# A change to a kernel

A Trainium2 kernel in raw Bass. Each change is traced through the code before it is run; then its result is given, and at the end why.

## The inputs

From the reference program:

~~~python
D_MODEL = 1024
BATCH = 1
SEQ = 1024
DEPTH = 1
DEC_BATCH = 8
DEC_SEQ = 8
PAST_LEN = 1024
PAGE_SIZE = 128
HEAD_DIM = 64
ATTN_GROUPS = ((128, 1), (512, 4), (2048, 16))
HEADS_PER_GROUP = 4
N_ATTN_HEADS = HEADS_PER_GROUP * len(ATTN_GROUPS)
ATTN_WIDTH = N_ATTN_HEADS * HEAD_DIM
ATTN_OUT_WIDTH = HEADS_PER_GROUP * HEAD_DIM
ROPE_THETA = 10000.0
SSD_D_INNER = D_MODEL
SSD_HEAD_DIM = 64
SSD_HEADS = SSD_D_INNER // SSD_HEAD_DIM
SSD_GROUPS = 2
SSD_HEADS_PER_GROUP = SSD_HEADS // SSD_GROUPS
SSD_STATE = 128
SSD_CONV = 4
SSD_CHUNK = 128
SSD_CONV_DIM = SSD_D_INNER + 2 * SSD_GROUPS * SSD_STATE
N_EXPERT_GROUPS = 4
EXPERTS_PER_GROUP = 8
N_EXPERTS = N_EXPERT_GROUPS * EXPERTS_PER_GROUP
TOP_K = 2
D_FF_EXPERT = 512
MOE_BLOCK = 128
NORM_EPS = 1e-6
IN_SPLITS = (ATTN_WIDTH, ATTN_WIDTH, ATTN_WIDTH, SSD_D_INNER, SSD_CONV_DIM, SSD_HEADS, D_MODEL, D_MODEL)
D_IN_PROJ = 6928
kernel_name = "hybrid_dilated_attn_ssd_hmoe_step"
~~~

The reference program's inputs, by name, type and shape:

~~~text
x_prompt: float32 [1, 1024, 1024]
x_sample: float32 [8, 8, 1024]
cache_kv_w128: float32 [1, 8, 128, 2, 4, 64]
cache_kv_w512: float32 [1, 8, 512, 2, 4, 64]
cache_kv_w2048: float32 [1, 8, 1024, 2, 4, 64]
state_conv: float32 [1, 8, 3, 1536]
state_ssm: float32 [1, 8, 16, 64, 128]
norm1_w: float32 [1, 1024]
w_in: float32 [1, 1024, 6928]
w_attn_br: float32 [1, 256, 1024]
w_ssd_br: float32 [1, 1024, 1024]
b_gate: float32 [1, 2, 1024]
w_out: float32 [1, 1024, 1024]
conv_w: float32 [1, 4, 1536]
conv_b: float32 [1, 1536]
dt_bias: float32 [1, 16]
A_log: float32 [1, 16]
D_skip: float32 [1, 16]
ssd_norm_w: float32 [1, 1024]
norm2_w: float32 [1, 1024]
w_router_coarse: float32 [1, 1024, 4]
b_router_coarse: float32 [1, 4]
w_router_fine: float32 [1, 1024, 32]
b_router_fine: float32 [1, 32]
w_expert_gate: float32 [1, 32, 1024, 512]
w_expert_up: float32 [1, 32, 1024, 512]
w_expert_down: float32 [1, 32, 512, 1024]
final_norm_w: float32 [1024]
~~~

## The kernel

This version passes the check below. Parts that the changes do not touch are left out, as marked.

~~~python
import concourse.bass as bass
from concourse import mybir
from contextlib import ExitStack, contextmanager
import numpy as np
f32 = mybir.dt.float32
bf16 = mybir.dt.bfloat16
f32r = mybir.dt.float32r
i32 = mybir.dt.int32
ALU = mybir.AluOpType
ACT = mybir.ActivationFunctionType
AX = mybir.AxisListType
ds = bass.ds
D = 1024
KT = D // 128
SEQ = 1024
NB, NT = 8, 8
SAMP = NB * NT
PAST = 1024
TILES = SEQ // 128 + 1
TOK = TILES * 128
HD = 64
HG = 4
GW = HG * HD
GROUPS = ((128, 1), (512, 4), (2048, 16))
AW = 3 * GW
DI = 1024
SH = 16
SN = 128
CONV = 4
XBC = DI + 4 * SN
ZOFF = 3 * AW
XOFF = ZOFF + DI
DTOFF = XOFF + XBC
GOFF = DTOFF + SH
NE = 32
FF = 512
NOVF = 16
# ... lines 38 to 40 left out
WCOL = 256
HIST = CONV - 1
TAIL = HIST * (1 + NB)
NCH = 384
# ... lines 45 to 47 left out
def one_pass(ap):
    return ap.bitcast(f32r)
def split(nc, dve, value, hi, lo):
    nc.vector.tensor_copy(one_pass(hi), value)
    dve.drain()
    nc.vector.tensor_tensor(one_pass(lo), value, hi, ALU.subtract)
    dve.drain()
def product(nc, out, pairs):
    n = len(pairs)
    for i, ((a_hi, a_lo), (b_hi, b_lo)) in enumerate(pairs):
        nc.tensor.matmul(out, one_pass(a_hi), one_pass(b_hi), start=(i == 0), stop=False)
        nc.tensor.matmul(out, one_pass(a_hi), one_pass(b_lo), start=False, stop=False)
# ... lines 60 to 72 stand in the diff
            return ctx.enter_context(nc.sbuf_tensor(f"a_{name}", shape, dt))
# ... lines 74 to 85 stand in the diff
        dtw = early[:, 7 * D + 512:7 * D + 512 + KT * SH].rearrange("p (k n) -> p k n", k=KT)
# ... lines 87 to 96 stand in the diff
        turned = ctx.enter_context(nc.psum_tensor("a_turned", [128, 2, KT, 128], f32))
# ... lines 98 to 113 stand in the diff
            return BLOCK_STEPS.index(i)
        def after_x(i):
            return i > 0 and PROJECT[i - 1][0] == "x"
        with nc.Block() as block:
            @block.sync
            def _(sp):
                def load_x(n):
                    if n >= 3:
# ... lines 122 to 150 stand in the diff
            def _(pool):
                nc.gpsimd.memset(xr[:, :, 0:HIST], 0.0).then_inc(s_zero, 1)
                for dst, src in ((dtw[:, :, :], w_in[:, :, DTOFF:DTOFF + SH]), (dt_bias[:, :], T["dt_bias"]),
                                 (conv_w[:, :, :], T["conv_w"]), (conv_b[:, :], T["conv_b"].rearrange("p a k -> p (a k)")),
                                 (a_log[:, :], T["A_log"])):
                    pool.dma_start(dst, src).then_inc(s_cw, 16)
                def move_cache(b):
                    for g, (window, _) in enumerate(GROUPS):
                        old = min(window, PAST)
                        keep = min(window, old + NT) - NT
                        pool.dma_start(T["s_kv"][g][0, b, 0:keep, :, :, :].rearrange("r a h d -> r (a h d)"),
                                       T["cache"][g][0, b, old - keep:old, :, :, :].rearrange("r a h d -> r (a h d)")
# ... lines 163 to 169 stand in the diff
                    if after_x(i):
                        for u in range(2):
                            n = 2 * PROJECT[i - 1][1] + u
                            pool.wait_ge(s_xt, n + 1)
                            pool.dma_start(T["xc_tm"][:, n * 128:(n + 1) * 128].rearrange("(t p) c -> p t c", p=128),
                                           xt[:, u, :, :]).then_inc(s_tst[u], 16)
                pool.dma_start(T["p_conv"][0, 0, :, :], tails[0:HIST, :]).then_inc(s_tst[0], 16)
                pool.dma_start(T["s_conv"][0].rearrange("b r c -> (b r) c"), tails[HIST:, :]).then_inc(s_tst[1], 16)
# ... lines 178 to 180 left out
            def _(dve):
                def scale_x(n):
# ... lines 183 to 186 left out
                    if n >= 3:
                        dve.wait_ge(s_turned, n - 2)
                    nc.vector.scalar_tensor_tensor(xn[:, u, :], x_in[:, u, :], ms[:, u, 1:2], w1b[:, :], ALU.mult, ALU.mult
                                                   ).then_inc(s_xn, 1)
                def low_x(n):
                    cols = slice(n * 128, (n + 1) * 128)
                    dve.wait_ge(s_xhi, n + 1)
# ... lines 194 to 206 stand in the diff
                    dve.drain()
                    nc.vector.tensor_scalar(da_cm, dt_cm[:, :], -1.0, None, ALU.mult)
                    dve.drain()
                    nc.vector.tensor_tensor(da_cm, dt_cm[:, :], da_cm, ALU.min).then_inc(s_dt, 1)
                    dve.wait_ge(s_dta, 2)
# ... lines 212 to 216 left out
                    for kind, dst in enumerate((T["dt_tm"], T["da_tm"])):
                        nc.vector.tensor_copy(dst[:, :, :], p_dt[:, kind * TILES * SH:(kind + 1) * TILES * SH].rearrange(
                            "p (t h) -> p t h", h=SH))
                    dve.drain()
                    nc.vector.memset(sums[:, :, REAL:], 0.0)
                    dve.drain()
                def convolve(n):
                    u = n % 2
                    dve.wait_ge(s_xr, n + 1)
                    dve.wait_ge(s_hist[u], (n // 2 + 1) * 16)
                    if n >= 2:
                        dve.wait_ge(s_cst[u], n // 2 * 16)
                        dve.wait_ge(s_pe, 3 * (n - 1))
                    sample = sums[:, u, SEQ:REAL].rearrange("p (b t) -> p b t", b=NB)
                    for k in range(CONV):
                        tap = conv_w[:, n, k:k + 1]
                        for dst, src in ((sums[:, u, 0:SEQ], xr[:, u, k:k + SEQ]), (sample, xs[:, u, :, k:k + NT])):
                            if k == 0:
                                last = nc.vector.tensor_scalar(dst, src, tap, conv_b[:, n:n + 1], ALU.mult, ALU.add)
                            else:
                                last = nc.vector.scalar_tensor_tensor(dst, src, tap, dst, ALU.mult, ALU.add)
                        if k < CONV - 1:
                            dve.drain()
                    last.then_inc(s_sums, 1)
                def take_turned(n):
                    u = n % 2
                    if n >= 2:
                        dve.wait_ge(s_tst[u], n // 2 * 16)
                    for f in range(3):
                        q = 3 * n + f
                        dve.wait_ge(s_pe, q + 1)
                        if f < 2:
                            nc.vector.tensor_copy(xt[:, u, 4 * f:4 * f + 4, :], pt[q % 2]).then_inc(s_ev, 1)
                        else:
                            nc.vector.tensor_copy(xt[:, u, 8, :], pt[q % 2][:, 0, :])
                            nc.vector.tensor_copy(tails[:, n * 128:(n + 1) * 128], pt[q % 2][0:TAIL, 1, :])
                            dve.drain()
                            dve.sem_inc(s_ev, 1)
                            dve.sem_inc(s_xt, 1)
# ... lines 256 to 258 left out
                split_block(0)
# ... lines 260 to 263 left out
                        scale_x(n + 2)
                dve.wait_ge(s_cw, 80)
                split(nc, dve, dtw[:, :, :], dtw_hi[:, :, :], dtw_lo[:, :, :])
                dve.sem_inc(s_dtw, 1)
                split_block(1)
# ... lines 269 to 285 stand in the diff
                    u = n % 3
                    act.wait_ge(s_x[u], (n // 3 + 1) * 16)
                    nc.scalar.activation(junk, x_in[:, u, :], ACT.Square, accum_out=ms[:, u, 0:1])
                    act.drain()
                    nc.scalar.activation(ms[:, u, 1:2], ms[:, u, 0:1], ACT.Sqrt, bias=eps[:, :], scale=1.0 / D).then_inc(s_std, 1)
                def high_x(n):
# ... lines 292 to 304 stand in the diff
                        q = FIRST_UNIT[i] + c
                        act.wait_ge(s_acc, q + 1)
                        nc.scalar.copy(dt_cm[:, c * NCH:(c + 1) * NCH], acc[q % NACC][0:SH, 0:NCH]).then_inc(s_out, 1)
                    act.drain()
                    act.sem_inc(s_dta, 1)
                def step_sizes_log():
                    act.wait_ge(s_cw, 80)
                    nc.scalar.activation(a_log[:, :], a_log[:, :], ACT.Exp)
                    act.wait_ge(s_dt, 1)
                    nc.scalar.activation(da_cm, da_cm, ACT.Exp)
                    act.drain()
                    nc.scalar.activation(da_cm, da_cm, ACT.Ln, bias=1.0)
                    act.drain()
                    act.sem_inc(s_dta, 1)
                def take_x(i, n):
                    u = n % 2
                    if n >= 2:
                        act.wait_ge(s_sums, n - 1)
                    for c, (t0, m) in enumerate(CHUNKS):
                        q = FIRST_UNIT[i] + len(CHUNKS) * u + c
                        act.wait_ge(s_acc, q + 1)
                        src, m = acc[q % NACC], min(m, SEQ - t0)
                        last = nc.scalar.copy(xr[:, u, HIST + t0:HIST + t0 + m], src[:, 0:m])
                        if c == len(CHUNKS) - 1:
                            new = src[:, m:m + SAMP].rearrange("p (b t) -> p b t", b=NB)
                            nc.scalar.copy(xs[:, u, :, HIST:], new)
                            if n >= 2:
                                act.wait_ge(s_pe, 3 * (n - 1))
                            nc.scalar.copy(tail[:, u, 0:HIST], src[:, m - HIST:m])
                            last = nc.scalar.copy(tail[:, u, HIST:].rearrange("p (b t) -> p b t", b=NB), new[:, :, NT - HIST:])
                        last.then_inc(s_out, 1)
                    act.drain()
                    act.sem_inc(s_xr, 1)
                def silu(n):
                    u = n % 2
                    act.wait_ge(s_sums, n + 1)
                    nc.scalar.activation(sums[:, u, :], sums[:, u, :], ACT.Silu).then_inc(s_xc, 1)
                    act.wait_ge(s_xc, n + 1)
                    act.dma_start(T["xc_cm"][n * 128:(n + 1) * 128, :], sums[:, u, :]).then_inc(s_cst[u], 16)
                act.wait_ge(s_row, 1)
                nc.scalar.copy(w1t[:, :], acc[0][0:KT, 0:128]).then_inc(s_row_bc, 1)
# ... lines 346 to 348 left out
                nc.scalar.copy(w1b[:, :], turned[:, 0, :, :].rearrange("p a b -> p (a b)")).then_inc(s_row_bc, 1)
# ... lines 350 to 352 left out
                    if n + 2 < TILES:
                        squares(n + 2)
                    if n >= 1:
                        store_tm(0, 0, n - 1)
                store_tm(0, 0, TILES - 1)
# ... lines 358 to 373 stand in the diff
                    act.wait_ge(s_cst[u], N_XB * 16)
            @block.tensor
            def _(pe):
                def turn(n):
                    pe.wait_ge(s_xn, n + 1)
                    if n >= 2:
                        pe.wait_ge(s_xlo, n - 1)
                    for k in range(KT):
                        last = nc.tensor.transpose(turned[:, n % 2, k, :], xn[:, n % 3, k * 128:(k + 1) * 128], ident[:, :])
                    last.then_inc(s_turned, 1)
                def free_acc(q):
                    if q >= NACC:
# ... lines 386 to 399 stand in the diff
                                                      for k in range(KT)]).then_inc(s_acc, 1)
                def turn_convolved(n):
                    u = n % 2
                    pe.wait_ge(s_xc, n + 1)
                    for f in range(3):
                        q = 3 * n + f
                        if q >= 2:
                            pe.wait_ge(s_ev, q - 1)
                        for t in range(4 * f, min(4 * f + 4, TILES)):
                            last = nc.tensor.transpose(pt[q % 2][:, t % 4, :], sums[:, u, t * 128:(t + 1) * 128], ident[:, :])
                        if f == 2:
                            last = nc.tensor.transpose(pt[q % 2][0:TAIL, 1, :], tail[:, u, :], ident[:, :])
                        last.then_inc(s_pe, 1)
                def turn_step_sizes():
                    pe.wait_ge(s_dt, 2)
                    for t in range(TILES):
                        for kind, src in ((0, dt_cm[:, :]), (1, da_cm)):
                            off = (kind * TILES + t) * SH
                            last = nc.tensor.transpose(p_dt[:, off:off + SH], src[:, t * 128:(t + 1) * 128], ident[0:SH, 0:SH])
                    last.then_inc(s_dtp, 1)
                pe.wait_ge(s_const, 32)
                nc.tensor.transpose(acc[0][0:KT, 0:128], w1c[:, :], ident[:, :]).then_inc(s_row, 1)
# ... lines 422 to 428 left out
                pe.wait_ge(s_split, 1)
# ... lines 430 to 434 left out
                for i, (kind, p) in enumerate(PROJECT):
                    if i == 0:
                        continue
                    if kind == "d":
                        pe.wait_ge(s_dtw, 1)
                        for c in range(3):
                            q, cols = FIRST_UNIT[i] + c, slice(c * NCH, (c + 1) * NCH)
# ... lines 442 to 459 stand in the diff
    return T["w_in"][0].rearrange("(k p) n -> p k n", p=128)[:, :, GOFF + n * 128:GOFF + n * 128 + 128]
def first_gate(T):
    return T["spare"].rearrange("p (k n) -> p k n", k=KT)
def first_z(T):
    return T["h0"][:, :, :, :].rearrange("p j b n -> p (j b n)")[:, 6144:8192].rearrange("p (k n) -> p k n", k=KT)
AHEAD_C, AHEAD_D, AHEAD_E, AHEAD_H, AHEAD_I = 16, 32, 48, 48 + 64, 48 + 64 + 16
class GateTiles:
    def __init__(self, nc, T, sem, ctx, tag, first, ahead, shared):
        def sb(name, shape):
            return ctx.enter_context(nc.sbuf_tensor(f"{tag}_{name}", shape, f32))
        self.nc, self.T, self.first, self.ahead = nc, T, first, ahead
        self.hi, self.lo = (sb(n, [128, 2, KT, 128]) for n in ("gate_w_hi", "gate_w_lo"))
        spare = first_gate(T)
        own = sb("gate_w", [128, 1 if shared else 2, KT, 128])
        self.raw = [spare, *(own[:, 0 if n % 2 and shared else n % 2, :, :] if n % 2 or not shared else spare
                             for n in range(1, GATE_TILES))]
        self.out = sb("gate_out", [128, len(CHUNKS), NCH])
        self.bias = sb("gate_bias", [128, 2 * KT])
        self.acc = [ctx.enter_context(nc.psum_tensor(f"{tag}_gate_acc{i}", [128, 512], f32)) for i in range(2)]
        self.s_w = [sem(f"{tag}_gate_w{u}") for u in range(2)]
        self.s_bias, self.s_split, self.s_acc, self.s_out = (sem(f"{tag}_gate_{n}") for n in ("bias", "split", "acc", "out"))
        self.s_stored = [sem(f"{tag}_gate_st{c}") for c in range(len(CHUNKS))]
    def load_bias(self, sp):
        sp.dma_start(self.bias[:, :], self.T["b_gate"].rearrange("p a k -> p (a k)")).then_inc(self.s_bias, 16)
    def load(self, sp, n):
        if n >= GATE_TILES:
            return
        if n >= 2:
            sp.wait_ge(self.s_split, n - 1)
        sp.dma_start(self.raw[n], gate_columns(self.T, self.first + n)).then_inc(self.s_w[n % 2], 16)
    def split(self, dve, n):
# ... lines 491 to 494 left out
        else:
            dve.wait_ge(self.s_w[n % 2], (n + 1) // 2 * 16)
        if n >= 2:
            dve.wait_ge(self.s_acc, len(CHUNKS) * (n - 1))
        hi, lo, raw = self.hi[:, n % 2, :, :], self.lo[:, n % 2, :, :], self.raw[n]
        if n == 0:
            self.nc.vector.memset(self.out[:, len(CHUNKS) - 1, :], 0.0)
        self.nc.vector.tensor_copy(one_pass(hi), raw)
        dve.drain()
        self.nc.vector.tensor_tensor(one_pass(lo), raw, hi, ALU.subtract).then_inc(self.s_split, 1)
    def multiply(self, pe, n, pieces):
        for p in pieces:
            c, part = divmod(p, len(PIECES))
            i, (t0, m) = n * len(CHUNKS) + c, CHUNKS[c]
            out = self.acc[i % 2][:, 0:m]
            if part == 0:
                pe.wait_ge(self.s_split, n + 1)
                if i >= 2:
                    pe.wait_ge(self.s_out, i - 1)
            for k in range(*PIECES[part]):
                w_hi, w_lo = (x[:, n % 2, k, :] for x in (self.hi, self.lo))
                x_hi, x_lo = (self.T[x][:, k, t0:t0 + m] for x in ("x_hi", "x_lo"))
                self.nc.tensor.matmul(out, one_pass(w_hi), one_pass(x_hi), start=(k == 0), stop=False)
                self.nc.tensor.matmul(out, one_pass(w_hi), one_pass(x_lo), start=False, stop=False)
                last = self.nc.tensor.matmul(out, one_pass(w_lo), one_pass(x_hi), start=False, stop=(k == KT - 1))
            if part == len(PIECES) - 1:
                last.then_inc(self.s_acc, 1)
    def store(self, act, n, c):
        i, m = n * len(CHUNKS) + c, CHUNKS[c][1]
        if i == 0:
            act.wait_ge(self.s_bias, 16)
        act.wait_ge(self.s_acc, i + 1)
        if n >= 1:
            act.wait_ge(self.s_stored[c], n * 16)
        self.nc.scalar.activation(self.out[:, c, 0:m], self.acc[i % 2][:, 0:m], ACT.Identity,
                                  bias=self.bias[:, self.first + n:self.first + n + 1]).then_inc(self.s_out, 1)
        act.wait_ge(self.s_out, i + 1)
# ... lines 532 to 536 left out
def phase_attention_prompt(nc, T, sem):
    with ExitStack() as ctx:
        def sb(name, shape, dt=f32):
            return ctx.enter_context(nc.sbuf_tensor(name, shape, dt))
        def pb(name, shape):
            return ctx.enter_context(nc.psum_tensor(name, shape, f32))
# ... lines 543 to 552 left out
        early = T["h0"][:, :, :, :].rearrange("p j b n -> p (j b n)")
        S = early[:, 0:3072].rearrange("p (g h k) -> p g h k", g=3, h=HG)
# ... lines 555 to 586 left out
        with nc.Block() as block:
            @block.sync
            def _(sp):
# ... lines 590 to 596 left out
                def work(t, u, j, more=True):
# ... lines 598 to 602 left out
                    for g in range(3):
                        for p0, n, r in rows(g, j, u):
                            c0 = 2 * AW + g * GW
                            sp.dma_start(v[p0:p0 + n, u, g, :], T["u_tm"][r, c0:c0 + GW]).then_inc(s_v[u][g], 16)
# ... lines 607 to 700 left out
            def _(act):
                for k in range(len(CHUNKS)):
                    gates.store(act, 0, k)
                for t in range(8):
# ... lines 705 to 728 left out
                    for g in range(3):
                        act.wait_ge(s_o, t * 3 + (g + 1))
                        nc.scalar.copy(out[:, u, g, 0:GW], p_o[:, 0:GW]).then_inc(s_oe, 1)
# ... lines 732 to 745 left out
            def _(pe):
# ... lines 747 to 764 left out
                def outputs(t, u, j, g, more):
# ... lines 766 to 784 left out
                    slots = (u,) if not wide else ((0, 1))
# ... lines 786 to 812 left out
class ZBlocks:
    def __init__(self, nc, T, sem, ctx, tag, raw):
        def sb(name, shape):
            return ctx.enter_context(nc.sbuf_tensor(f"{tag}_{name}", shape, f32))
        self.nc, self.T, self.raw = nc, T, raw
        self.hi, self.lo = (sb(n, [128, 2, KT, WCOL]) for n in ("z_w_hi", "z_w_lo"))
        self.out = sb("z_out", [128, 4, WCOL])
        self.acc = [ctx.enter_context(nc.psum_tensor(f"{tag}_z_acc{i}", [128, 512], f32)) for i in range(2)]
        self.s_w, self.s_split, self.s_acc, self.s_out = (sem(f"{tag}_z_{n}") for n in ("w", "split", "acc", "out"))
        self.s_stored = [sem(f"{tag}_z_st{i}") for i in range(4)]
    def load(self, sp, b):
        if b >= 1:
            sp.wait_ge(self.s_split, b + 1)
        k = slice(KT // 2 if b == 0 else 0, KT)
        sp.dma_start(self.raw[:, k, :], z_columns(self.T, b)[:, k, :]).then_inc(self.s_w, 16)
    def split(self, dve, b):
        for a, (k0, k1) in enumerate(Z_HALVES if b == 0 else ((0, KT),)):
            if b == 0 and a == 0:
                dve.wait_ge(self.T["s_ahead"], AHEAD_D)
            else:
                dve.wait_ge(self.s_w, (b + 1) * 16)
            if b >= 2:
                dve.wait_ge(self.s_acc, TILES * (b - 1))
            hi, lo = (x[:, b % 2, k0:k1, :] for x in (self.hi, self.lo))
            self.nc.vector.tensor_copy(one_pass(hi), self.raw[:, k0:k1, :])
            dve.drain()
            self.nc.vector.tensor_tensor(one_pass(lo), self.raw[:, k0:k1, :], hi, ALU.subtract).then_inc(self.s_split, 1)
    def multiply(self, pe, h):
# ... lines 841 to 843 left out
        if m == 0 and b == 0:
            pe.wait_ge(self.s_split, part + 1)
        if part == 0:
            if m == 0 and b >= 1:
                pe.wait_ge(self.s_split, b + 2)
            if i >= 2:
                pe.wait_ge(self.s_out, i - 1)
        for k in range(*Z_HALVES[part]):
            x_hi, x_lo = (self.T[x][:, k, rows] for x in ("x_hi", "x_lo"))
            w_hi, w_lo = (x[:, b % 2, k, :] for x in (self.hi, self.lo))
# ... lines 854 to 870 left out
def phase_attention_sample(nc, T, sem):
    with ExitStack() as ctx:
        def sb(name, shape, dt=f32):
            return ctx.enter_context(nc.sbuf_tensor(f"d_{name}", shape, dt))
        def pb(name, shape):
            return ctx.enter_context(nc.psum_tensor(f"d_{name}", shape, f32))
        def sm(name):
            return sem(f"d_{name}")
        CT = 9
        HB = NB // 2
        UNITS_K = 2 * CT
        NR, NK = 6, 3
# ... lines 883 to 890 left out
        early = T["h0"][:, :, :, :].rearrange("p j b n -> p (j b n)")
        raw = early[:, 0:NR * HB * GW].rearrange("p (s j c) -> p s j c", s=NR, j=HB)
# ... lines 893 to 906 left out
        s_top, s_wt, s_joined, s_turned, s_taken = (sm(n) for n in ("top", "wt", "joined", "turned", "taken"))
# ... lines 908 to 913 left out
        def place(c):
            return (0, 0) if c == 0 else (1 + (c - 1) // 4, (c - 1) % 4)
# ... lines 916 to 1066 left out
                    nc.vector.tensor_copy(T["ya_T"][:, :, t * 128:(t + 1) * 128], p_join[:, :, :]).then_inc(s_taken, 1)
# ... lines 1068 to 1294 left out
class DecayRows:
    def __init__(self, nc, sem, ctx, tag):
        def sb(name, shape, dt=bf16):
            return ctx.enter_context(nc.sbuf_tensor(f"{tag}_{name}", shape, dt))
# ... lines 1299 to 1322 left out
def phase_ssd_prompt(nc, T, sem):
    with ExitStack() as ctx:
        def sb(name, shape, dt=f32):
            return ctx.enter_context(nc.sbuf_tensor(f"e_{name}", shape, dt))
        def pb(name, shape):
            return ctx.enter_context(nc.psum_tensor(f"e_{name}", shape, f32))
        def sm(name):
            return sem(f"e_{name}")
# ... lines 1331 to 1360 left out
        s_x, s_xd, s_yd, s_yfree, s_st, s_ste, s_y, s_ho, s_hp, s_h0 = (
            sm(n) for n in ("x", "xd", "yd", "yfree", "st", "ste", "y", "ho", "hp", "h0"))
        s_out = [sm(f"out{u}") for u in range(2)]
# ... lines 1364 to 1372 left out
        with nc.Block() as block:
# ... lines 1374 to 1444 left out
            def _(dve):
                def sums(n):
# ... lines 1447 to 1655 left out
def phase_ssd_sample(nc, T, sem):
    with ExitStack() as ctx:
        def sb(name, shape, dt=f32):
            return ctx.enter_context(nc.sbuf_tensor(f"f_{name}", shape, dt))
        def pb(name, shape):
            return ctx.enter_context(nc.psum_tensor(f"f_{name}", shape, f32))
        def sm(name):
            return sem(f"f_{name}")
# ... lines 1664 to 1695 left out
        s_x, s_const, s_cols, s_z, s_zero = (sm(n) for n in ("x", "const", "cols", "z", "zero"))
# ... lines 1697 to 1699 left out
        s_B, s_C, s_yd, s_yo, s_y, s_st, s_h, s_hs, s_out = (
# ... lines 1701 to 1709 left out
        moved = T["s_ssm"][0].rearrange("b (j a) c n -> j (a c) b n", a=2)
# ... lines 1711 to 1903 left out
def phase_merge(nc, T, sem):
    with ExitStack() as ctx:
        def sb(name, shape, dt=f32):
            return ctx.enter_context(nc.sbuf_tensor(f"h_{name}", shape, dt))
        def sm(name):
            return sem(f"h_{name}")
        KA = GW // 128
# ... lines 1911 to 1914 left out
        w_hi, w_lo = sb("w_hi", [128, 2, KA + KT, 128]), sb("w_lo", [128, 2, KA + KT, 128])
# ... lines 1916 to 1920 left out
        s_in, s_w = [sm(f"in{u}") for u in range(4)], sm("w")
        s_sig = [sm(f"sig{i}") for i in range(3)]
        s_rms, s_rec, s_na, s_yh, s_wn, s_wh = (sm(n) for n in ("rms", "rec", "na", "yh", "wn", "wh"))
        s_n, s_t, s_hi, s_lo, s_ya, s_split, s_mm, s_ev, s_open, s_merged = (
# ... lines 1925 to 1934 left out
        with nc.Block() as block:
            @block.sync
            def _(sp):
# ... lines 1938 to 1941 left out
                def load_weights(j):
                    cols = slice(256 * j, 256 * j + 256)
# ... lines 1944 to 1972 left out
            def _(dve):
# ... lines 1974 to 2000 left out
                def attention(c):
                    t0, m = CHUNKS[c]
                    cols = slice(t0, t0 + m)
# ... lines 2004 to 2043 left out
            def _(act):
# ... lines 2045 to 2054 left out
                def attention_high(c):
                    cols = slice(CHUNKS[c][0], CHUNKS[c][0] + CHUNKS[c][1])
# ... lines 2057 to 2082 left out
            def _(pe):
# ... lines 2084 to 2096 left out
                def products(n, c):
                    u, q = n % 2, n * NC + c
                    t0, m = CHUNKS[c]
                    cols = slice(t0, t0 + m)
# ... lines 2101 to 2121 left out
def phase_out_router(nc, T, sem):
    with ExitStack() as ctx:
        def sb(name, shape, dt=f32):
            return ctx.enter_context(nc.sbuf_tensor(f"i_{name}", shape, dt))
        def sm(name):
            return sem(f"i_{name}")
        NR, NQ, QCOL, FIRST = 36, 4, D // 4, 3
# ... lines 2129 to 2139 left out
        s_x, s_st, s_hn_st = ([sm(f"{n}{u}") for u in range(3)] for n in ("x", "st", "hs"))
# ... lines 2141 to 2145 left out
        with nc.Block() as block:
# ... lines 2147 to 2171 left out
            def _(dve):
                nc.vector.memset(eps[:, :], EPS).then_inc(s_eps, 1)
                def split_m(t):
                    if t >= 3:
                        dve.wait_ge(s_mm, t - 2)
                    hi, lo = m_hi[:, :, t % 3, :], m_lo[:, :, t % 3, :]
# ... lines 2178 to 2222 left out
            def _(act):
# ... lines 2224 to 2238 left out
                def take_turned(n):
                    u = n % 3
                    act.wait_ge(s_n, n + 1)
                    act.dma_start(T["hn"][tile(n), :], hn[:, u, :]).then_inc(s_hn_st[u], 16)
                    for half in range(2):
                        act.wait_ge(s_t, 2 * n + half + 1)
                        nc.scalar.copy(hnT[:, 4 * half:4 * half + 4, :], p_t[:, :, :]).then_inc(s_te, 1)
# ... lines 2246 to 2325 left out
class ExpertBuffers:
    def __init__(self, nc, ctx, tag, n, weights):
        def sb(name, shape, dt=f32):
            return ctx.enter_context(nc.sbuf_tensor(f"{tag}_{name}", shape, dt))
        def pb(name, shape):
            return ctx.enter_context(nc.psum_tensor(f"{tag}_{name}", shape, f32))
# ... lines 2332 to 2343 left out
NRAW = 4
EARLY, AT_ONCE, LISTS = 6, 3, 4
WEIGHT = KT * FF
GATE, UP, DOWN = 0, 1, 2
WEIGHT_ORDER = [(GATE, 0), (UP, 0)] + [x for n in range(1, NE) for x in ((GATE, n), (UP, n), (DOWN, n - 1))] + [(DOWN, NE - 1)]
WEIGHT_PLACE = {x: c for c, x in enumerate(WEIGHT_ORDER)}
def expert_weight(T, c):
    kind, e = WEIGHT_ORDER[c]
    return T[("w_expert_gate", "w_expert_up", "w_expert_down")[kind]][0, e].rearrange("(p k) n -> p (k n)", p=128)
ROWS_IN_SLOT = WEIGHT // D
def last_rows(T, t, m):
    slot = (3 * NE - NRAW + t // ROWS_IN_SLOT) % NRAW
    return T["expert_raw"][:, slot, :].rearrange("p (t c) -> p t c", c=D)[:, t % ROWS_IN_SLOT:t % ROWS_IN_SLOT + m, :]
def phase_experts(nc, T, sem):
    with ExitStack() as ctx:
        def sb(name, shape, dt=f32):
            return ctx.enter_context(nc.sbuf_tensor(f"k_{name}", shape, dt))
        def pb(name, shape):
            return ctx.enter_context(nc.psum_tensor(f"k_{name}", shape, f32))
        def sm(name):
            return sem(f"k_{name}")
        raw = T["expert_raw"]
        KF = FF // 128
        w_hi, w_lo = sb("w_hi", [128, 3, WEIGHT]), sb("w_lo", [128, 3, WEIGHT])
        ident, ids = sb("ident", [128, 128]), sb("ids", [128, 2], i32)
        rows = sb("rows", [128, 2, D])
        x_hi, x_lo = sb("x_hi", [128, 2, KT, 128]), sb("x_lo", [128, 2, KT, 128])
# ... lines 2371 to 2376 left out
        before, upto, ones, iota = (raw[:, NRAW - 1, 128 * i:128 * (i + 1)] for i in range(4))
# ... lines 2378 to 2406 left out
        s_id, s_row, s_out = ([sm(f"{n}{u}") for u in range(2)] for n in ("id", "row", "out"))
# ... lines 2408 to 2413 left out
        with nc.Block() as block:
# ... lines 2415 to 2482 left out
            def _(act):
# ... lines 2484 to 2492 left out
                def silu(n):
                    act.wait_ge(s_gate, n + 1)
                    if n > 0:
                        act.wait_ge(s_hid, n)
                    nc.scalar.activation(act_g[:, :], p_g[n % 2][:, :], ACT.Silu).then_inc(s_silu, 1)
# ... lines 2498 to 2535 left out
            def _(dve):
# ... lines 2537 to 2601 left out
                def early(n):
# ... lines 2603 to 2640 left out
                        nc.vector.tensor_copy(T["slots"][:, :, k], slotf[:, k, :])
# ... lines 2642 to 2692 left out
            def _(pe):
                def turn(n):
# ... lines 2695 to 2697 left out
                    cols = rows[:, n % 2, :].rearrange("p (a k) -> p k a", k=KT)
# ... lines 2699 to 2701 left out
                def weighted(acc, kind, xs, k0, k1, width, c0):
                    pairs = []
                    for k in range(k0, k1):
                        cols = slice(k * width + c0, k * width + c0 + 512)
# ... lines 2706 to 2720 left out
                def turn_hidden(n):
# ... lines 2722 to 2724 left out
                    cols = hid[:, :].rearrange("p (a k) -> p k a", k=KF)
# ... lines 2726 to 2775 left out
def phase_overflow(nc, T, sem):
    with ExitStack() as ctx:
        B = ExpertBuffers(nc, ctx, "l", 1, ExpertWeights(nc, ctx, "l", 1))
        table = ctx.enter_context(nc.sbuf_tensor("l_table", [1, NOVF + 1], i32))
        def sm(name):
            return sem(f"l_{name}")
        s_seen = sm("seen")
        s_tab, s_id, s_row, s_w, s_xt, s_xe, s_gu, s_silu, s_hid, s_ht, s_hte, s_down, s_out, s_done = (
# ... lines 2784 to 2791 left out
        def blocks(eng, body):
            eng.wait_ge(s_tab, 32)
            count = eng.value_load(table[0:1, NOVF:NOVF + 1], min_val=0, max_val=NOVF)
            with eng.If(0 < count):
                with eng.Fori(0, NOVF) as k:
                    with eng.If(k < count):
                        body(k)
# ... lines 2799 to 2866 left out
def phase_combine(nc, T, sem):
    with ExitStack() as ctx:
        def sb(name, shape, dt=f32):
            return ctx.enter_context(nc.sbuf_tensor(f"m_{name}", shape, dt))
        def sm(name):
            return sem(f"m_{name}")
# ... lines 2873 to 3060 left out
def kernel(**inputs):
# ... lines 3062 to 3082 left out
    T = {}
    for name, a in arrays.items():
        kind = "ExternalInput"
        T[name.split("_", 1)[1]] = nc.dram_tensor(name, a.shape, _mybir.dt.from_np(a.dtype), kind=kind).ap()
    outs = output_shapes()
    for name, shape in outs:
        T[name] = nc.dram_tensor(f"out_{name}", shape, _mybir.dt.float32, kind="ExternalOutput").ap()
# ... lines 3090 to 3094 left out
~~~

## The check

Each version is built for the chip and then run in the instruction-level simulator with its race detector on. The run must end, and the outputs must be finite and agree with the reference within bounds. A version can fail by a data race, a semaphore race, a deadlock, NaN or inf, wrong values, a read of memory that it has not written, or a refusal by the build. The simulator fills memory that was never written with NaN and refuses most reads of bytes that still belong to an earlier tile.

## Change 1, to the kernel above

~~~diff
--- before.py
+++ after.py
@@ -60,13 +60,14 @@
         last = nc.tensor.matmul(out, one_pass(a_lo), one_pass(b_hi), start=False, stop=(i == n - 1))
     return last
 N_TM, N_XB = ZOFF // WCOL, XBC // WCOL
-PROJECT = ([("t", 0), ("d", 0), ("t", 1)] + [x for p in range(N_XB) for x in (("x", p), ("t", p + 2))]
-           + [("t", n) for n in range(N_XB + 2, N_TM)])
+PROJECT = [("t", 0), ("d", 0), ("x", 0), ("x", 1), ("x", 2), ("p", 1), ("x", 3), ("p", 3), ("x", 4), ("p", 5), ("x", 5), ("p", 7)]
 CHUNKS = [(0, 384), (384, 384), (768, 320)]
 REAL = SEQ + SAMP
-UNITS = {"t": TILES, "x": 2 * len(CHUNKS), "d": 3}
+UNITS = {"t": TILES, "p": TILES, "x": 2 * len(CHUNKS), "d": 3}
 FIRST_UNIT = [sum(UNITS[kind] for kind, _ in PROJECT[:i]) for i in range(len(PROJECT) + 1)]
-BLOCK_STEPS = [i for i, (kind, _) in enumerate(PROJECT) if kind != "d"]
+BLOCK_STEPS = [i for i, (kind, _) in enumerate(PROJECT) for _ in range({"d": 0, "p": 2}.get(kind, 1))]
+BLOCK_SLOTS = [0, 1, 0, 2, 0, 1, 2, 0, 1, 2, 0, 1, 2, 0, 1]
+BLOCK_RAW = [0, 0] + [1 + b % 3 for b in range(2, 15)]
 def phase_project(nc, T, sem):
     with ExitStack() as ctx:
         def sb(name, shape, dt=f32):
@@ -74,12 +75,14 @@
         def sm(name):
             return sem(f"a_{name}")
         NX = XBC // 128
-        NACC, NST = 4, 6
+        NACC, NST = 4, 3
         w_in = T["w_in"][0].rearrange("(k p) n -> p k n", p=128)
         x_hi, x_lo = T["x_hi"], T["x_lo"]
         early = T["h0"][:, :, :, :].rearrange("p j b n -> p (j b n)")
         x_in, xn = (early[:, i * 3 * D:(i + 1) * 3 * D].rearrange("p (u d) -> p u d", u=3) for i in range(2))
-        w, w_hi, w_lo = (sb(n, [128, 2, KT * WCOL]) for n in ("w", "w_hi", "w_lo"))
+        w = sb("w", [128, KT * WCOL])
+        w_hi, w_lo = (sb(n, [128, KT, 2, WCOL]) for n in ("w_hi", "w_lo"))
+        third_hi, third_lo = (sb(n, [128, KT, WCOL]) for n in ("third_hi", "third_lo"))
         ident, eps = T["eye"], sb("eps", [128, 1])
         w1c, w1t, w1b = sb("w1c", [128, KT]), sb("w1t", [KT, 128]), T["spare"]
         conv_w, conv_b = sb("conv_w", [128, NX, CONV]), sb("conv_b", [128, NX])
@@ -87,10 +90,10 @@
         dtw_hi, dtw_lo = (sb(n, [128, KT, SH]) for n in ("dtw_hi", "dtw_lo"))
         dt_bias, a_log, neg_a, dt_cm = sb("dt_bias", [SH, 1]), sb("a_log", [SH, 1]), sb("neg_a", [SH, 1]), sb("dt_cm", [SH, TOK])
         ms = sb("ms", [128, 3, 2])
-        o_tm = early[:, 6 * D:6 * D + NST * WCOL].rearrange("p (i n) -> p i n", i=NST)
+        o_tm = early[:, 6 * D:6 * D + NST * 2 * WCOL].rearrange("p (i n) -> p i n", i=NST)
         xr, xs = sb("xr", [128, 2, HIST + SEQ]), sb("xs", [128, 2, NB, HIST + NT])
         tail, tails = sb("tail", [128, 2, TAIL]), sb("tails", [TAIL, XBC])
-        sums, xt = sb("sums", [128, 2, TOK]), sb("xt", [128, 2, TILES, 128])
+        sums, xt = sb("sums", [128, 2, TOK]), T["ya_T"][:, :, :].rearrange("p j (t n) -> p j t n", n=128)
         da_cm = sums[0:SH, 1, :]
         junk = sums[:, 0, 0:D]
         acc = [ctx.enter_context(nc.psum_tensor(f"a_acc{i}", [128, 512], f32)) for i in range(NACC)]
@@ -98,16 +101,28 @@
         pt = [turned[:, i, 0:4, :] for i in range(2)]
         p_dt = turned[:, 1, 4:8, :].rearrange("p a b -> p (a b)")
         s_const, s_cw, s_eps, s_row, s_row_bc = sm("const"), sm("cw"), sm("eps"), sm("rowt"), sm("rowbc")
-        s_x, s_w = [sm(f"x{u}") for u in range(3)], [sm(f"w{u}") for u in range(2)]
+        s_x, s_w = [sm(f"x{u}") for u in range(3)], [sm(f"w{u}") for u in range(4)]
         s_std, s_xn, s_turned, s_xhi, s_xlo = (sm(n) for n in ("std", "xn", "turned", "xhi", "xlo"))
         s_split, s_acc, s_out, s_dtw, s_dt, s_dta, s_dtp, s_dte = (
             sm(n) for n in ("split", "acc", "out", "dtw", "dt", "dta", "dtp", "dte"))
         s_st = [sm(f"st{i}") for i in range(NST)]
         s_hist, s_cst, s_tst = ([sm(f"{n}{i}") for i in range(2)] for n in ("hist", "cst", "tst"))
         s_zero, s_xr, s_sums, s_xc, s_pe, s_ev, s_xt = (sm(n) for n in ("zero", "xr", "sums", "xc", "pe", "ev", "xt"))
-        n_tiles_stored = N_TM * TILES
-        def block_cols(kind, n):
-            return {"t": n * WCOL, "x": XOFF + n * WCOL}[kind]
+        n_tiles_stored = (1 + (N_TM - 1) // 2) * TILES
+        def raw_place(b):
+            i = BLOCK_RAW[b] - 1
+            return tm(early[:, i * KT * WCOL:(i + 1) * KT * WCOL] if i >= 0 else w)
+        def place(x, s):
+            if s == 2:
+                return (third_hi, third_lo)[x][:, :, :]
+            return (w_hi, w_lo)[x][:, :, s, :]
+        def blocks(i):
+            return [b for b, j in enumerate(BLOCK_STEPS) if j == i]
+        def last_in(slots, b):
+            return max([a for a in range(b) if slots[a] == slots[b]], default=None)
+        def block_cols(b):
+            kind, n = PROJECT[BLOCK_STEPS[b]]
+            return XOFF + n * WCOL if kind == "x" else (n + b - BLOCK_STEPS.index(BLOCK_STEPS[b])) * WCOL
         def tm(w):
             return w.rearrange("p (k n) -> p k n", n=WCOL)
         def block_of(i):
@@ -122,29 +137,34 @@
                         sp.wait_ge(s_xn, n - 2)
                     sp.dma_start(x_in[:, n % 3, :], T["x_all"][n * 128:(n + 1) * 128, :]).then_inc(s_x[n % 3], 16)
                 def load_w(b):
-                    if b >= 2:
-                        sp.wait_ge(s_split, b - 1)
-                    kind, n = PROJECT[BLOCK_STEPS[b]]
-                    c = block_cols(kind, n)
-                    sp.dma_start(tm(w[:, b % 2, :]), w_in[:, :, c:c + WCOL]).then_inc(s_w[b % 2], 16)
+                    a = last_in(BLOCK_RAW, b)
+                    if a is not None:
+                        sp.wait_ge(s_split, a + 1)
+                    elif BLOCK_RAW[b] > 0:
+                        sp.wait_ge(s_turned, TILES)
+                    c = block_cols(b)
+                    sp.dma_start(raw_place(b), w_in[:, :, c:c + WCOL]).then_inc(s_w[BLOCK_RAW[b]], 16)
+                def load_history(p):
+                    for u in range(2):
+                        n = 2 * p + u
+                        if n >= 2:
+                            sp.wait_ge(s_sums, n - 1)
+                        sp.dma_start(xs[:, u, :, 0:HIST], T["state_conv"][n * 128:(n + 1) * 128, :, :]).then_inc(s_hist[u], 16)
                 load_x(0)
                 sp.dma_start(ident[:, :], T["ident"]).then_inc(s_const, 16)
                 sp.dma_start(w1c[:, :], T["norm1_w"].rearrange("p a k -> p (a k)")).then_inc(s_const, 16)
                 load_w(0)
                 load_x(1)
                 load_x(2)
-                load_w(1)
                 for n in range(3, TILES):
                     load_x(n)
+                load_history(0)
+                load_w(1)
                 for b in range(2, len(BLOCK_STEPS)):
                     load_w(b)
                     kind, p = PROJECT[BLOCK_STEPS[b]]
                     if kind == "x":
-                        for u in range(2):
-                            n = 2 * p + u
-                            if n >= 2:
-                                sp.wait_ge(s_sums, n - 1)
-                            sp.dma_start(xs[:, u, :, 0:HIST], T["state_conv"][n * 128:(n + 1) * 128, :, :]).then_inc(s_hist[u], 16)
+                        load_history(p)
                 sp.wait_ge(s_xn, TILES)
                 sp.dma_start(first_gate(T), gate_columns(T, 0)).then_inc(T["s_ahead"], 16)
             @block.gpsimd
@@ -163,7 +183,7 @@
                                        ).then_inc(T["s_cache"], 16)
                 moved = 0
                 for i, (kind, p) in enumerate(PROJECT):
-                    if kind == "t" and i > 0 and moved < NB:
+                    if i >= 2 and moved < NB:
                         pool.wait_ge(s_split, block_of(i))
                         move_cache(moved)
                         moved += 1
@@ -194,13 +214,14 @@
                     nc.vector.tensor_tensor(one_pass(x_lo[:, :, cols]), turned[:, n % 2, :, :], x_hi[:, :, cols], ALU.subtract
                                             ).then_inc(s_xlo, 1)
                 def split_block(b):
-                    dve.wait_ge(s_w[b % 2], (b // 2 + 1) * 16)
-                    if b >= 2:
-                        dve.wait_ge(s_acc, FIRST_UNIT[BLOCK_STEPS[b - 2] + 1])
-                    nc.vector.tensor_copy(one_pass(w_hi[:, b % 2, :]), w[:, b % 2, :])
-                    dve.drain()
-                    nc.vector.tensor_tensor(one_pass(w_lo[:, b % 2, :]), w[:, b % 2, :], w_hi[:, b % 2, :], ALU.subtract
-                                            ).then_inc(s_split, 1)
+                    a = last_in(BLOCK_SLOTS, b)
+                    dve.wait_ge(s_w[BLOCK_RAW[b]], (BLOCK_RAW[:b].count(BLOCK_RAW[b]) + 1) * 16)
+                    if a is not None:
+                        dve.wait_ge(s_acc, FIRST_UNIT[BLOCK_STEPS[a] + 1])
+                    raw, hi, lo = raw_place(b), place(0, BLOCK_SLOTS[b]), place(1, BLOCK_SLOTS[b])
+                    nc.vector.tensor_copy(one_pass(hi), raw)
+                    dve.drain()
+                    nc.vector.tensor_tensor(one_pass(lo), raw, hi, ALU.subtract).then_inc(s_split, 1)
                 def step_sizes():
                     dve.wait_ge(s_dta, 1)
                     nc.vector.tensor_scalar(dt_cm[:, :], dt_cm[:, :], dt_bias[:, :], None, ALU.add)
@@ -269,17 +290,16 @@
                 for i, (kind, p) in enumerate(PROJECT):
                     if i == 0 or kind == "d":
                         continue
-                    if block_of(i) + 1 < len(BLOCK_STEPS):
-                        split_block(block_of(i) + 1)
+                    for b in blocks(i + 1):
+                        split_block(b)
                     if i == 2:
                         step_sizes()
                         dve.wait_ge(s_zero, 1)
-                    if kind == "x":
-                        convolve(2 * p)
-                        convolve(2 * p + 1)
-                    if after_x(i):
-                        take_turned(2 * PROJECT[i - 1][1])
-                        take_turned(2 * PROJECT[i - 1][1] + 1)
+                    for u in range(2):
+                        if after_x(i):
+                            take_turned(2 * PROJECT[i - 1][1] + u)
+                        if kind == "x":
+                            convolve(2 * p + u)
             @block.scalar
             def _(act):
                 def squares(n):
@@ -292,13 +312,14 @@
                     act.wait_ge(s_turned, n + 1)
                     nc.scalar.copy(one_pass(x_hi[:, :, n * 128:(n + 1) * 128]), turned[:, n % 2, :, :]).then_inc(s_xhi, 1)
                 def store_tm(i, n, m):
-                    q, j = FIRST_UNIT[i] + m, n * TILES + m
+                    q, j = FIRST_UNIT[i] + m, (n + 1) // 2 * TILES + m
+                    width = 2 * WCOL if n else WCOL
                     act.wait_ge(s_acc, q + 1)
                     if j >= NST:
                         act.wait_ge(s_st[j % NST], j // NST * 16)
-                    nc.scalar.copy(o_tm[:, j % NST, :], acc[q % NACC][:, 0:WCOL]).then_inc(s_out, 1)
+                    nc.scalar.copy(o_tm[:, j % NST, 0:width], acc[q % NACC][:, 0:width]).then_inc(s_out, 1)
                     act.wait_ge(s_out, q + 1)
-                    act.dma_start(T["u_tm"][m * 128:(m + 1) * 128, n * WCOL:(n + 1) * WCOL], o_tm[:, j % NST, :]
+                    act.dma_start(T["u_tm"][m * 128:(m + 1) * 128, n * WCOL:n * WCOL + width], o_tm[:, j % NST, 0:width]
                                   ).then_inc(s_st[j % NST], 16)
                 def step_sizes_in(i):
                     for c in range(3):
@@ -358,16 +379,18 @@
                 for i, (kind, p) in enumerate(PROJECT):
                     if kind == "d":
                         step_sizes_in(i)
-                    elif kind == "t" and i > 0:
+                    elif kind == "p":
                         for m in range(TILES):
                             store_tm(i, p, m)
-                            if i == 2 and m == 0:
-                                step_sizes_log()
-                            if after_x(i) and m in (0, 3):
-                                silu(2 * PROJECT[i - 1][1] + m // 3)
+                            if after_x(i) and m in (0, 2):
+                                silu(2 * PROJECT[i - 1][1] + m // 2)
                     elif kind == "x":
-                        take_x(i, 2 * p)
-                        take_x(i, 2 * p + 1)
+                        if i == 2:
+                            step_sizes_log()
+                        for u in range(2):
+                            if after_x(i):
+                                silu(2 * PROJECT[i - 1][1] + u)
+                            take_x(i, 2 * p + u)
                 for i in range(NST):
                     act.wait_ge(s_st[i], len(range(i, n_tiles_stored, NST)) * 16)
                 for u in range(2):
@@ -386,14 +409,14 @@
                         pe.wait_ge(s_out, q - NACC + 1)
                     return acc[q % NACC]
                 def unit_tm(i, m):
-                    slot, q = block_of(i) % 2, FIRST_UNIT[i] + m
-                    hi, lo = tm(w_hi[:, slot, :]), tm(w_lo[:, slot, :])
+                    count, q = len(blocks(i)), FIRST_UNIT[i] + m
                     cols = slice(m * 128, (m + 1) * 128)
-                    product(nc, free_acc(q)[:, 0:WCOL], [((x_hi[:, k, cols], x_lo[:, k, cols]), (hi[:, k, :], lo[:, k, :]))
-                                                         for k in range(KT)]).then_inc(s_acc, 1)
+                    hi, lo = (x[:, :, :, :].rearrange("p k s n -> p k (s n)")[:, :, 0:count * WCOL] for x in (w_hi, w_lo))
+                    product(nc, free_acc(q)[:, 0:count * WCOL], [((x_hi[:, k, cols], x_lo[:, k, cols]), (hi[:, k, :], lo[:, k, :]))
+                                                                 for k in range(KT)]).then_inc(s_acc, 1)
                 def unit_cm(i, u, c):
-                    slot, q = block_of(i) % 2, FIRST_UNIT[i] + len(CHUNKS) * u + c
-                    hi, lo = (tm(x[:, slot, :])[:, :, u * 128:(u + 1) * 128] for x in (w_hi, w_lo))
+                    slot, q = BLOCK_SLOTS[block_of(i)], FIRST_UNIT[i] + len(CHUNKS) * u + c
+                    hi, lo = (place(x, slot)[:, :, u * 128:(u + 1) * 128] for x in (0, 1))
                     t0, m = CHUNKS[c]
                     cols = slice(t0, t0 + m)
                     product(nc, free_acc(q)[:, 0:m], [((hi[:, k, :], lo[:, k, :]), (x_hi[:, k, cols], x_lo[:, k, cols]))
@@ -442,18 +465,20 @@
                             product(nc, free_acc(q)[0:SH, 0:NCH], [((dtw_hi[:, k, :], dtw_lo[:, k, :]), (x_hi[:, k, cols], x_lo[:, k, cols]))
                                                                    for k in range(KT)]).then_inc(s_acc, 1)
                         continue
-                    pe.wait_ge(s_split, block_of(i) + 1)
-                    if kind == "t":
+                    pe.wait_ge(s_split, blocks(i)[-1] + 1)
+                    if kind == "p":
                         for m in range(TILES):
                             unit_tm(i, m)
-                            if i == 2 and m == 4:
-                                turn_step_sizes()
-                            if after_x(i) and m in (2, 6):
+                            if after_x(i) and m in (1, 4):
                                 turn_convolved(2 * PROJECT[i - 1][1] + m // 4)
                     else:
                         for u in range(2):
                             for c in range(len(CHUNKS)):
                                 unit_cm(i, u, c)
+                            if i == 2 and u == 0:
+                                turn_step_sizes()
+                            if after_x(i):
+                                turn_convolved(2 * PROJECT[i - 1][1] + u)
 GATE_TILES = 8
 PIECES = ((0, 3), (3, 6), (6, KT))
 def gate_columns(T, n):
~~~

### Trace

1. Hunks in the diff's order.
 - `PROJECT`, `UNITS`, `BLOCK_STEPS`, `BLOCK_SLOTS`, `BLOCK_RAW`: new step order, paired "p" steps, operand slots and raw places.
 - Buffers: `NST` 6 to 3, `w` single, `w_hi`/`w_lo` as [KT, 2, WCOL], new `third_hi`/`third_lo`, `o_tm` 512 wide, `xt` on `T["ya_T"]`.
 - `s_w` four semaphores; helpers `raw_place`, `place`, `blocks`, `last_in`, `block_cols`.
 - sync: `load_w` waits, `load_history` split out. gpsimd: move condition. vector: `split_block`, interleaved `take_turned`/`convolve`. scalar: `store_tm`, silu and log placement. tensor: `unit_tm`, `unit_cm`, turn placement.

2. Tables. `PROJECT` gives steps 0 t0, 1 d, 2 x0, 3 x1, 4 x2, 5 p1, 6 x3, 7 p3, 8 x4, 9 p5, 10 x5, 11 p7. `FIRST_UNIT` = 0, 9, 12, 18, 24, 30, 39, 45, 54, 60, 69, 75, 84. `BLOCK_STEPS` = 0,2,3,4,5,5,6,7,7,8,9,9,10,11,11: 15 entries, as many as the slot and raw tables. `N_TM` = 2304/256 = 9; the pairs 1-2, 3-4, 5-6, 7-8 plus block 0 cover it. Every "p" pair sits in slots 0 and 1, in order.

3. Space. `w`, `w_hi`, `w_lo` took 3 × 16384 B; now 8192 + 2 × 16384 + 2 × 8192 = 57344 B, up 8192. The removed `xt` was 2 × 9 × 128 × 4 = 9216 B. Net the phase shrinks by 1024 B. `o_tm` is 3 × 512 = 1536 columns, 6144 to 7680, exactly where `dtw` starts.

4. `xt` on `ya_T`. Do shape and lifetime fit? Attention writes `T["ya_T"][:, :, t * 128:(t + 1) * 128]` from a turned join and `KA` is 2, so [128, 2, 1152] is consistent and gives [128, 2, 9, 128]. Its allocation is left out. Gpsimd stores read it under `s_tst`; the closing waits at lines 178 to 180 are also left out. The old buffer equally needed those waits. Nothing printed uses `ya_T` during this phase, and later phases write it before merging.

5. Raw places. Blocks 0 and 1 use `w`; block 2 uses place 3 (4096 to 6144), block 3 place 1 (0 to 2048), block 4 place 2. These lie over `x_in` (0 to 3072) and `xn` (3072 to 6144). Can the load overwrite live data? `sp.wait_ge(s_turned, TILES)` means all nine transposed tiles have left `xn`, each after `s_xn`, after `s_std`. The matrix engine completes in order, so 9 covers them all. Block 5 (place 3) waits `s_split` 3, whose increment is on the `lo` subtraction, the last raw read. Block 1 waits `s_split` 1. Closed by those waits.

6. `s_w`. Can two DMAs on one semaphore mix? The Trainium skill's DMA page warns that shared in-flight DMAs fill each other's counts. Each later load on a place waits for the split that already waited for the earlier full count. Counts: block 1 needs 32 on `s_w[0]`, block 5 needs 32 on `s_w[3]`. No mixture.

7. Operand slots. Split waits on `s_acc`: b2 9, b3 none (fresh third), b4 24, b5 18, b6 30, b7 and b8 39, b9 45, b10 and b11 54, b12 60, b13 and b14 69. Each is the end of the step that last read the slot. `blocks(i + 1)` splits 2; 3; 4,5; 6; 7,8; 9; 10,11; 12; 13,14; nothing at step 11. Tensor waits `blocks(i)[-1] + 1`: 2, 3, 4, 6 and so on, 15 last. Ordered.

8. Shapes. `unit_tm` at step 0 takes 256 columns, slot 0; "p" takes 512, which is 2048 B, one bank, and the moving limit of 512. `place` gives [128, 8, 256], as `raw_place` does. `tm(w)` calls `rearrange` on the buffer object instead of a slice; `tensor.rearrange` is ordinary use, so no refusal is shown.

9. Loads against splits. Could sync block on history? After load 2, `load_history(1)` waits `s_sums` 1 and 2: convolve 0 and 1, at vector step 2, which needs only load 2. Load 3 follows, then history 2 waits 3 and 4 (step 3, needing load 3). Loads 4 and 5 serve step 4. Load 9 precedes history 4, which waits 7 and 8 from step 6. Load 12 precedes history 5, which waits 9 and 10 from step 8. No cycle.

10. Step 2. Scalar: `step_sizes_log()` needs `s_dt` 1. Vector: split 2 (`s_acc` 9), first half of `step_sizes`, `s_dta` 2, then the turned sizes. Tensor: units 12 to 14 (the last needs `s_out` 11; scalar reaches 12 in `step_sizes_in`), then `turn_step_sizes` waits `s_dt` 2. All proceeds. `da_cm` lies in `sums` half 1, and the transposes finish before the vector memset and convolve. `p_dt` is the fourth bank of `turned`, apart from both `pt`; its previous tile was consumed before the vector reached `step_sizes`.

11. Step 3, the tightest interleave. Tensor: units 18 to 20, then `turn_convolved(0)`: `s_xc` 1 comes from `silu(0)`, issued before `take_x(3, 2)`. Its q=2 needs `s_ev` 1, from vector `take_turned(0)`, which comes before `convolve(2)`. Scalar's tail write waits `s_pe` 3, reached then. `s_xr` 3 follows and `convolve(2)` waits `s_cst[0]` 16 and `s_pe` 3, both supplied. Then units 21 to 23, `silu(1)`, and q=5 with `s_ev` 4 from `take_turned(1)`; `take_x(3, 3)` waits `s_pe` 6; `convolve(3)` follows. Does `convolve(2)` overwrite `sums` half 0 before its transpose or store? The two waits close it.

12. Middle, steps 5 and 6. Scalar `silu(4)` after m=0, `silu(5)` after m=2; tensor turns after m=1 and m=4 (m//4 = 0, 1). Unit 34 needs `s_out` 31, given by m=0. Vector `split_block(6)` needs `s_acc` 30 and load 6, then the turns. At step 6 `take_x(6, 6)` waits `s_sums` 5 and `s_pe` 15, both met. Last: step 10 convolves 10 and 11, step 11 turns them.

13. Stores. `j` = 0..8, then 9, 18, 27, 36 plus m: 45 in all, as `n_tiles_stored` says. Slot j%3 waits j//3·16. Columns of p7: 1792 to 2304. `s_acc`, `s_out` are one per unit.

14. Gpsimd. Steps 2 to 11 offer ten turns for `NB` = 8 moves. Stores of `xt` run at steps 3, 4, 5, 7, 9, 11; `take_turned(4)` waits `s_tst[0]` 32, from stores 0 and 2. The last x step is followed by step 11, so tiles 10 and 11 are stored before the tails. Every move is made.

15. Weighing. No fault was found in waits, slots or shapes. The riskiest new access is the weight load over `x_in`/`xn`, closed by `sp.wait_ge(s_turned, TILES)`; after it comes `xt` on `ya_T`, whose allocation and last wait are unprinted. The forecast is a pass.

Verdict before the run: it passes the check (chance of passing: 84 in 100).

### Result

The version passed the check. It also gave the right result on a Trainium2 chip.

## Why change 1 passed

A near version deadlocked:

~~~text
DeadlockException: Deadlock detected!
simulate(): machine quiescent with 24 timeline(s) still parked — deadlock:
  core 0 I-1185: parked on SemWait { wait: SyncWait { sync_type: semaphore, id: 116, ant_name: Some("a_xn"), wait_mode: sem_ge_imm, wait_value: Some(2), wait_reg: None }, receive_overhead_ns: 29 }
  core 0 I-132: parked on SemWait { wait: SyncWait { sync_type: semaphore, id: 120, ant_name: Some("a_split"), wait_mode: sem_ge_imm, wait_value: Some(1), wait_reg: None }, receive_overhead_ns: 8 }
[cut]
~~~

From that version to this one:

~~~diff
--- before.py
+++ after.py
@@ -141,5 +141,5 @@
                     if a is not None:
                         sp.wait_ge(s_split, a + 1)
-                    else:
+                    elif BLOCK_RAW[b] > 0:
                         sp.wait_ge(s_turned, TILES)
                     c = block_cols(b)
~~~

The rule comes from the code. In `load_w`, blocks whose raw place lies over `x_in` or `xn` (`BLOCK_RAW[b] > 0`, first met by blocks 2, 3 and 4) must wait `s_turned` 9. Block 0 must not, because its place is the separate buffer `w` and `load_w(0)` stands on the sync queue before `load_x(1)` and `load_x(2)`. The condition `elif BLOCK_RAW[b] > 0` keeps both true. Block 1 takes the other branch, `s_split` 1, and stands after every `load_x`.

In the near version, plain `else` sent block 0 to `sp.wait_ge(s_turned, TILES)`. Only x tile 0 had been issued, so `s_xn` could reach 1 and no further, and nine turned tiles needed the loads queued behind the wait. The message agrees: one instruction is parked on `a_xn` at 2, likely `turn(1)`, whose wait is `n + 1`. The other waits for `a_split` 1, likely the gpsimd wait before the first cache move, since block 0 was never loaded or split. The message as printed does not show the sync wait; that it was parked follows from the code.

For blocks 2, 3 and 4 the kept wait comes after all nine x loads, so it can be met and still protects `x_in` and `xn`.

The trace in hindsight. The forecast was right. Steps 5 to 7 decided it, with step 9 on load order. The gap is in step 5: it tests the wait for blocks 2 and up but never asks whether block 0, issued before x tiles 1 and 2, must skip it, and step 9 begins only after load 2. Step 4 rested on the left-out allocation of `ya_T` and on the left-out closing waits, and step 10 on left-out lines of the turned sizes. The passing runs settle, for these inputs, that the `ya_T` view builds and gives right values and that `tm(w)` on the buffer itself is accepted.

To carry over. When a load gains a wait because its destination now overlays buffers still in use, check for every trip, above all the first, whether that trip uses the overlay and whether the loads that satisfy the wait stand ahead of it on the same queue.
